# A change to a kernel

A Trainium2 kernel in raw Bass. Each change is traced through the code before it is run; then its result is given, and at the end why.

## The inputs

From the reference program:

~~~python
D_MODEL = 1024
BATCH = 1
SEQ = 1024
DEPTH = 2
DEC_BATCH = 1
DEC_SEQ = 64
PAST_LEN = 512
CHUNK = 64
QBLK = 128
N_A = DEPTH // 2
N_B = DEPTH - N_A
H_A = 8
DK_A = 64
DV_A = 2 * DK_A
QA = H_A * 2 * DK_A
H_B = 16
KV_B = 4
G_B = H_B // KV_B
DH_B = 64
D_FF = 2816
CONV_W = 3
PLE_DIM = 256
N_BUCKETS = 32
MAX_DIST = 128
EPS = 1e-6
NEG = -1e30
kernel_name = "yoco_diffattn_fox_stream_step"
_drawn_inputs = setup_inputs
def setup_inputs(seed: int = 0) -> dict:
    key = jax.random.key(seed)
    ks = jax.random.split(key, 32)
    def nrm(k, shape, scale):
        return jax.random.normal(k, shape, jnp.float32) * scale
    D = D_MODEL
    return {
        'x_prompt': nrm(ks[0], (BATCH, SEQ, D), 1.0),
        'x_sample': nrm(ks[1], (DEC_BATCH, DEC_SEQ, D), 1.0),
        'p_prompt': nrm(ks[2], (DEPTH, BATCH, SEQ, PLE_DIM), 1.0),
        'p_sample': nrm(ks[3], (DEPTH, DEC_BATCH, DEC_SEQ, PLE_DIM), 1.0),
        'cache_a_k': nrm(ks[4], (N_A, DEC_BATCH, H_A, PAST_LEN, 2 * DK_A), 1.0),
        'cache_a_v': nrm(ks[5], (N_A, DEC_BATCH, H_A, PAST_LEN, DV_A), 1.0),
        'cache_b_k': nrm(ks[6], (DEC_BATCH, KV_B, PAST_LEN, DH_B), 1.0),
        'cache_b_v': nrm(ks[7], (DEC_BATCH, KV_B, PAST_LEN, DH_B), 1.0),
        'cache_b_logf': jax.nn.log_sigmoid(nrm(ks[8], (DEC_BATCH, H_B, PAST_LEN), 1.0) + 2.0),
        'state_ffn_conv': nrm(ks[9], (DEPTH, DEC_BATCH, CONV_W - 1, 2 * D_FF), 1.0),
        'attn_norm': 1.0 + nrm(ks[10], (DEPTH, D), 0.01),
        'w_qkv_a': nrm(ks[11], (N_A, D, 3 * QA), D ** -0.5),
        'lambda_qk': nrm(ks[12], (N_A, 4, DK_A), 0.1),
        'subln_a': 1.0 + nrm(ks[13], (N_A, DV_A), 0.01),
        'w_o_a': nrm(ks[14], (N_A, H_A * DV_A, D), (H_A * DV_A) ** -0.5),
        'rel_bias': nrm(ks[15], (N_BUCKETS, H_A), 0.5),
        'kv_norm': 1.0 + nrm(ks[16], (D,), 0.01),
        'w_kvf_b': nrm(ks[17], (D, 2 * KV_B * DH_B + H_B), D ** -0.5),
        'b_f': 2.0 + nrm(ks[18], (H_B,), 0.1),
        'w_q_b': nrm(ks[19], (N_B, D, H_B * DH_B), D ** -0.5),
        'w_o_b': nrm(ks[20], (N_B, H_B * DH_B, D), (H_B * DH_B) ** -0.5),
        'ffn_norm': 1.0 + nrm(ks[21], (DEPTH, D), 0.01),
        'w_ffn_in': nrm(ks[22], (DEPTH, D, 2 * D_FF), D ** -0.5),
        'ffn_conv_w': nrm(ks[23], (DEPTH, CONV_W, 2 * D_FF), CONV_W ** -0.5),
        'ffn_conv_b': nrm(ks[24], (DEPTH, 2 * D_FF), 0.01),
        'w_ffn_out': nrm(ks[25], (DEPTH, D_FF, D), D_FF ** -0.5),
        'ple_norm': 1.0 + nrm(ks[26], (DEPTH, D), 0.01),
        'w_ple_gate': nrm(ks[27], (DEPTH, D, D), D ** -0.5),
        'w_ple_proj': nrm(ks[28], (DEPTH, PLE_DIM, D), PLE_DIM ** -0.5),
        'final_norm': 1.0 + nrm(ks[29], (D,), 0.01),
    }
def setup_inputs(seed=0):
    import zlib
    import numpy as np
    out = dict(_drawn_inputs(seed))
    spreads = {}
    factors = {'cache_b_logf': 28.199,
     'attn_norm': 4.536,
     'subln_a': 7.956,
     'kv_norm': 23.065,
     'ffn_norm': 5.054,
     'ffn_conv_b': 7.19,
     'ple_norm': 64.0,
     'final_norm': 34.438,
     'cache_a_k': 8.0,
     'cache_a_v': 8.0,
     'cache_b_k': 3.498,
     'cache_b_v': 5.118,
     'b_f': 3.295}
    for name, (base, spread) in spreads.items():
        noise = np.random.default_rng([zlib.crc32(name.encode()), seed]).standard_normal(out[name].shape)
        drawn = base * np.exp(spread * noise) if base else spread * noise
        out[name] = __import__('jax').numpy.asarray(drawn.astype(out[name].dtype))
    for name, factor in factors.items():
        out[name] = (out[name] * factor).astype(out[name].dtype)
    return out
~~~

## The kernel

This version passes the check below. Parts that the changes do not touch are left out, as marked.

~~~python
from contextlib import ExitStack
import numpy as np
import concourse.bass as bass
from concourse import mybir
F32 = mybir.dt.float32
F32R = mybir.dt.float32r
ALU = mybir.AluOpType
ACT = mybir.ActivationFunctionType
AX = mybir.AxisListType
P = 128
D = 1024
KT = D // P
TP, TS = 1024, 64
T = TP + TS
PAST = 512
# ... lines 16 to 19 left out
HB, KVB, DHB = 16, 4, 64
# ... lines 21 to 24 left out
SEGS = [(0, 384), (384, 384), (768, 320)]
BLOCKS = [(128 * b, 128) for b in range(8)] + [(T - 128, 128)]
NK = TP + PAST + TS
RELW = 384
CHUNK = 1024
A_CHUNKS, A_JOBS = 8, 6 * 2 + 2 * 11
F_UNIT = (4, 8)
F_OUT = (2, 22)
F_GROUPS = NFF // 2
# ... lines 34 to 36 left out
B_CHUNKS, B_JOBS = 4, 2 * 2 + 2 * 11
# ... lines 38 to 52 left out
def groups_of(kind, t):
    if t < 8:
        blocks = [(128 * b, b, 0) for b in range(t + 1)]
    else:
        blocks = [(128 * b, 9 + b, 0) for b in range(4)] + [(PAST + TS - 128, 8, 64)]
    size = 4 if kind == "A" else 2
    return [blocks[a:a + size] for a in range(0, len(blocks), size)]
# ... lines 60 to 64 left out
ADDS = {"A": 0, "F0": 96, "B": 96 + 24 * F_GROUPS, "F1": 192 + 24 * F_GROUPS}
GS = {"A": group_starts("A"), "B": group_starts("B")}
NG = {k: v[-1] for k, v in GS.items()}
# ... lines 68 to 74 left out
def program(nc, x_prompt, x_sample, p_prompt, p_sample, cache_a_k, cache_a_v, cache_b_k, cache_b_v,
# ... lines 76 to 81 left out
    with ctx:
        base = (nc.sbuf_base + 63) // 64 * 64
        names = [0]
        def place(word, shape, dt=F32):
            names[0] += 1
            return nc.alloc_sbuf_tensor_at(f"t{names[0]}", shape, dt, offset=base + 4 * word).ap()
# ... lines 88 to 107 left out
        rz = small[:, 48:56]
# ... lines 109 to 117 left out
        pick = small[:, 32:48]
        S0 = C0 + 1600
# ... lines 120 to 129 left out
        N0 = S0 + 14944
# ... lines 131 to 140 left out
        act_hi = place(S0, [P, 2, T], F32R)
        act_lo = place(S0 + 2 * T, [P, 2, T], F32R)
        O0 = S0 + 4 * T + 2 * PAST
        o_raw = place(O0, [P, 2, T])
        V0 = O0 + 2 * T
        v_a = place(V0, [P, 9, 2, P], F32R)
        PA = V0 + 2304
        p_a = [place(PA + 4096 * s, [P, 2, 1024]) for s in range(2)]
# ... lines 149 to 159 left out
        osq = place(PA + 8064 + T, [P, P])
        END = PA + 8192 + T
# ... lines 162 to 174 stand in the diff
        ff_lo = [place(S0 + 4 * T * b + 2 * T, [P, 2, T], F32R) for b in range(2)]
        ubuf = [place(S0 + 8 * T + 1096 * s, [P, T + 4]) for s in range(2)]
# ... lines 177 to 186 left out
        F0 = S0 + 6784 + NK
        fb = [place(F0 + T * s, [16, T]) for s in range(6)]
        c_first = place(F0 + T, [16, NK], F32R)
# ... lines 190 to 196 stand in the diff
        rel_dram = nc.dram_tensor("rel_rows_dram", [P, 8, RELW], F32, kind="Internal")
        def sem(name):
# ... lines 199 to 207 left out
        gemm_done, chunk_done = sem("gemm_done"), sem("chunk_done")
        sq_done, acc_done, mean_done, rstd_done = sem("sq_done"), sem("acc_done"), sem("mean_done"), sem("rstd_done")
        hn_done, hh_done, hl_done = sem("hn_done"), sem("hh_done"), sem("hl_done")
        q_high, qkv_kept = sem("q_high"), sem("qkv_kept")
# ... lines 212 to 215 left out
        t_done, t_high, t_free = sem("t_done"), sem("t_high"), sem("t_free")
        s_done, max_done, exp_done = sem("s_done"), sem("max_done"), sem("exp_done")
        rz_done, ratio_done, diff_done = sem("rz_done"), sem("ratio_done"), sem("diff_done")
        pv_done, o_done, osq_done, orstd_done, on_done = sem("pv_done"), sem("o_done"), sem("osq_done"), sem("orstd_done"), sem("on_done")
        ot_done, ot_kept = sem("ot_done"), sem("ot_kept")
        act_high, act_low = sem("act_high"), sem("act_low")
        add_done = sem("add_done")
# ... lines 223 to 230 left out
        pick_made, gates_cleared, q_paired, picked = sem("pick_made"), sem("gates_cleared"), sem("q_paired"), sem("picked")
        scaled0, scaled1 = sem("scaled0"), sem("scaled1")
        o_half, o_first = sem("o_half"), sem("o_first")
# ... lines 234 to 240 left out
        def reg(i, per, const):
            return i * per + const
        def unit_counts(kind, i, u):
            if kind == "A":
                return dict(
                    first=isinstance(i, int) and u == 0, s=lambda k: reg(i, 36, 18 * u + k), n=lambda k: reg(i, 18, 9 * u + k),
                    T=lambda k: reg(i, 2 * T_A, T_A * u + 8 + k), H=lambda k: reg(i, 2 * H_A_, H_A_ * u + 2 + k),
                    V=lambda k: reg(i, 2 * NG["A"], NG["A"] * u + k))
            t0, h0, v0, nb = 8 * T_A + T_KVF, 8 * H_A_, 8 * NG["A"], NG["B"]
            return dict(
                first=False, b=lambda k: reg(i, 18, 9 * u + k), s=lambda k: reg(i, 36, 144 + 18 * u + k), n=lambda k: reg(i, 18, 72 + 9 * u + k),
                T=lambda k: reg(i, T_B, t0 + 4 + nb * u + k), H=lambda k: reg(i, T_B, h0 + 4 + nb * u + k),
                V=lambda k: reg(i, 2 * nb, v0 + nb * u + k))
        block = ctx.enter_context(nc.Block())
        @block.sync
        def _(sp):
# ... lines 257 to 274 left out
            def rows_chunk(c, i, per, w, r0, half):
                dst = w_raw[c % 2][:, :].rearrange("p (k n) -> p k n", n=512)
                src = w.rearrange("(k p) n -> p k n", p=P)[:, bass.ds(r0, 2), 512 * half:512 * half + 512]
# ... lines 278 to 326 left out
        def _(pool):
# ... lines 328 to 333 left out
            def split(slot, loads, before, c):
# ... lines 335 to 337 left out
                pool.tensor_tensor(w_hi[slot], w_raw[slot], zero.broadcast_to([P, CHUNK]), ALU.add).then_inc(w_high, 1)
# ... lines 339 to 350 left out
        def _(pe):
# ... lines 352 to 355 left out
            def column_jobs(c, i, per, before=None, first_h=None, segments=(0, 1, 2)):
                slot = c % 2
                if 0 in segments:
                    pe.wait_ge(w_split, reg(i, per, c + 1))
                for s in segments:
                    a, n = SEGS[s]
                    if before is not None:
                        before(s)
                    for k in range(KT):
                        if first_h is not None:
                            pe.wait_ge(hl_done, first_h + KT * s + k + 1)
                        m = three(ps[:, s, 0:n], w_hi[slot][:, 128 * k:128 * k + 128],
# ... lines 368 to 374 stand in the diff
                    for n in range(4):
                        for s, (a, w) in enumerate(SEGS):
# ... lines 377 to 382 stand in the diff
                                m = three(out, w_hi[slot][:, cc:cc + 128], w_lo[slot][:, cc:cc + 128],
                                          hi[:, k, a:a + w], lo[:, k, a:a + w], k == 0, k == 1)
                            m.then_inc(gemm_done if j % 12 < 11 else chunk_done, 1)
            def norm(n):
# ... lines 387 to 389 left out
                for s, (a, w) in enumerate(SEGS):
# ... lines 391 to 415 left out
            def transposes(srcs, index, freed, bank):
                if not (isinstance(freed, int) and freed == 0):
                    pe.wait_ge(t_free, freed)
                for b, src in enumerate(srcs):
                    rows = src.shape[0]
                    m = pe.transpose(ps[:, bank, 128 * b:128 * b + rows], src, ident[0:rows, 0:rows])
                m.then_inc(t_done, 1)
            def scores_a(t, m, uc):
# ... lines 424 to 427 left out
                lo, hi = 64 * m, 64 * m + 64
# ... lines 429 to 446 left out
            def next_queries(uc, following, t):
                if following is not None and 9 <= t <= 11:
                    c, i, per = following
                    column_jobs(c, i, per, lambda s: pe.wait_ge(exp_done, uc["s"](17 if s < 2 else 18)),
                                segments=(t - 9,))
            def attention_a(uc, following):
                def values(t, g):
                    k = GS["A"][t] + g
                    if g == 0 and (t or not uc["first"]):
                        pe.wait_ge(o_done, uc["n"](t))
                    pe.wait_ge(t_free, uc["T"](k + 1))
                    groups = groups_of("A", t)
                    for b, (_, vi, r) in enumerate(groups[g]):
                        v = vc[r:P, vi - 9] if vi >= 9 else v_a[r:P, vi]
                        for part in (aT_hi, aT_lo):
                            mm = pe.matmul(ps[:, 6, 0:256], part[r:P, k % 2, 128 * b:128 * b + 128],
                                           v.rearrange("p a d -> p (a d)"), start=g == 0 and b == 0 and part is aT_hi,
                                           stop=g == len(groups) - 1 and b == len(groups[g]) - 1 and part is aT_lo,
                                           skip_group_check=True)
                    mm.then_inc(pv_done, 1)
                for t in range(13):
                    u, v = t - 2, t - 3
                    groups = groups_of("A", u) if 0 <= u <= 8 else []
# ... lines 470 to 486 left out
            def turn_output(t, uc):
                pe.wait_ge(on_done, uc["n"](t + 1))
                if t or not uc["first"]:
                    pe.wait_ge(ot_kept, uc["n"](t))
                pe.transpose(ps[:, 7, 0:P], otok[t % 2][:, :], ident[:, :]).then_inc(ot_done, 1)
            def scores_b(t, m, uc):
                e = 2 * t + m
                if e >= 2:
                    pe.wait_ge(exp_done, uc["s"](e - 1))
                a, b = columns(t)
                width, first = (128 * (t + 1), 0) if t < 8 else (PAST + TS, TP)
                for c0 in range(0, width, 512):
                    c1 = min(c0 + 512, width)
                    out = psf[:, 1024 * m + c0:1024 * m + c1]
                    pe.matmul(out, q_both[:, m, a:b], k_twice[:, first + c0:first + c1], start=True, stop=False,
                              skip_group_check=True)
                    pe.matmul(out, q_pick[:, m, a:b], k_gates[:, first + c0:first + c1], start=False, stop=c1 < width,
                              skip_group_check=True)
                w = 128 if t < 8 else TS
                pe.matmul(psf[:, 1024 * m + width - w:1024 * m + width], ident_r[:, :], causal_r[:, P - w:P], start=False,
                          stop=True, skip_group_check=True).then_inc(s_done, 1)
            def attention_b(uc, following):
                def values(t, g):
                    k = GS["B"][t] + g
                    if g == 0:
                        pe.wait_ge(o_done, uc["n"](max(t - 1, 0)))
                    pe.wait_ge(t_free, uc["T"](k + 1))
                    groups = groups_of("B", t)
                    for b, (_, vi, r) in enumerate(groups[g]):
                        for part in (bT_hi, bT_lo):
                            mm = pe.matmul(ps[:, 6 + t % 2, 0:256], v_both[r:P, vi, :],
                                           part[r:P, k % 2, 256 * b:256 * b + 256],
                                           start=g == 0 and b == 0 and part is bT_hi,
# ... lines 520 to 547 stand in the diff
                    uc = unit_counts("A", i, u)
                    tb = T_A * u
                    jobs = 9 * u
                    def bank_free(part):
                        return lambda s: pe.wait_ge(qkv_kept, reg(i, 18, jobs + 3 * part + s - 2))
                    def free(k):
                        return reg(i, 2 * T_A, max(tb + k - 1, 0))
                    if u == 0:
                        column_jobs(0, i, A_CHUNKS, None, 0 if first else None)
                    if u == 0 and not first:
                        pe.wait_ge(add_done, reg(i, 24, 0))
# ... lines 559 to 563 left out
                    pe.wait_ge(w_split, reg(i, A_CHUNKS, c + 1))
                    for s, (a, n) in enumerate(SEGS):
# ... lines 566 to 571 left out
                        if s == 0:
                            pe.wait_ge(qkv_kept, reg(i, 18, jobs + 6))
                            for g in range(3):
                                transposes([raw[:, a0:a0 + 128] for a0, _ in BLOCKS[4 * g:4 * g + 4]], g, free(2 + g),
                                           4 + g % 2)
                    pe.wait_ge(qkv_kept, reg(i, 18, jobs + 9))
                    for g in range(3):
                        transposes([raw[:, a0:a0 + 128] for a0, _ in BLOCKS[4 * g:4 * g + 4]], g, free(5 + g),
                                   4 + (g + 1) % 2)
                    pe.wait_ge(k_low, reg(i, 6, 3 * u + 3))
# ... lines 582 to 589 stand in the diff
                pair_a(i, False)
            def ffn(l):
                c0 = at[f"F{l}"][0]
                u0, a0 = 3 * NU * l, ADDS[f"F{l}"]
# ... lines 594 to 641 left out
            c0, _ = at["K"]
# ... lines 643 to 649 left out
            cb = at["B"][0]
            def group_b(i, first):
                tb = 8 * T_A + T_KVF
                for u in range(2):
                    uc = unit_counts("B", i, u)
                    if u == 0:
                        column_jobs(cb, i, B_CHUNKS, None, 96 if first else None)
                        pe.wait_ge(add_done, reg(i, 24, ADDS["B"]))
# ... lines 658 to 660 left out
                                [kdup[:, 8, :]] if g == 2 else [kdup[:, 9 + b, :] for b in range(4)])
                            transposes(srcs, g, reg(i, T_B, tb + g - 1), 4 + g % 2)
                        pe.wait_ge(t_free, reg(i, T_B, tb + 4))
# ... lines 664 to 675 stand in the diff
            ffn(1)
            ple(1)
            norm(7)
            for b, (a0, _) in enumerate(BLOCKS):
# ... lines 680 to 689 left out
        def _(act):
# ... lines 691 to 728 left out
            for b in range(9):
                if b >= 2:
                    act.wait_ge(x_turned, 2 * (b - 1))
                rows, src = (P, x_prompt[0, 128 * b:128 * b + 128, :]) if b < 8 else (TS, x_sample[0])
                act.dma_start(xtok[b % 2][0:rows, :], src).then_inc(tok_loaded[b % 2], 16)
                if b == 1:
                    act.wait_ge(consts_loaded, 112)
                    act.activation(ident_r, ident, ACT.Copy).then_inc(setup_a, 1)
                    act.activation(causal_r, causal_in, ACT.Copy).then_inc(setup_a, 1)
                    act.wait_ge(setup_v, 2)
                    act.activation(lexp, lsum, ACT.Exp).then_inc(setup_a, 1)
                    for h in range(8):
                        act.wait_ge(rel_made, h + 1)
                        act.activation(rel_rows[:, h, :], ps[:, h, 0:RELW], ACT.Copy).then_inc(rel_copied, 1)
# ... lines 743 to 747 left out
            def high(kind, t, g, uc, th):
                k, per = GS[kind][t] + g, 128 if kind == "A" else 256
                n = per * len(groups_of(kind, t)[g])
                act.wait_ge(t_done, uc["T"](k + 1))
                if k >= 2:
                    act.wait_ge(pv_done, uc["V"](k - 1))
                act.activation(th[:, k % 2, 0:n], ps[:, 4 + k % 2, 0:n], ACT.Copy).then_inc(t_high, 1)
            def exponentials(t, m, uc, probs):
# ... lines 756 to 762 stand in the diff
                    u, v = t - 2, t - 4
                    if v >= 0:
                        c = 2 * (v % 4)
                        act.wait_ge(o_done, uc["n"](v + 1))
                        act.activation(osq, otok[v % 2], ACT.Square, scale=rz[:, c:c + 1],
# ... lines 768 to 772 left out
                        act.activation(root, root, ACT.Exp, scale=-0.5).then_inc(orstd_done, 1)
# ... lines 774 to 776 left out
                        act.wait_ge(v_stored, uc["k_stored"])
                        act.wait_ge(v_low, uc["v"])
# ... lines 779 to 822 stand in the diff
                    act.activation(q_hi[:, a:a + n], ps[:, s, 0:n], ACT.Copy, scale=0.125).then_inc(q_high, 1)
            act.wait_ge(hl_done, 24)
            act.wait_ge(rel_stored, 16)
            act.preload_act_table_set("natural_log_exp_and_others")
            with act.Fori(0, 4) as i:
                for u in range(2):
# ... lines 829 to 832 left out
                    act.dma_start(kc_raw, cache_a_k[0, 0].rearrange("h (b p) d -> h p b d", p=P)[bass.ds(head, 1)]
# ... lines 834 to 838 left out
                    for g in range(2):
                        act.wait_ge(t_done, uc["T"](g + 1 - 8))
                        act.activation(kc_hi[:, 256 * g:256 * g + 256], ps[:, 4 + g, 0:256], ACT.Copy).then_inc(t_high, 1)
                    act.wait_ge(bias_masked, reg(i, 2, u + 1))
                    act.activation(bias_hi, bias_raw, ACT.Copy).then_inc(side_high, 1)
                    act.activation(vc[:, :, 0, :], vc_raw, ACT.Copy).then_inc(side_high, 1)
                    for s, (a, n) in enumerate(SEGS):
                        act.wait_ge(qkv_kept, reg(i, 18, 9 * u + 3 + s + 1))
                        act.activation(k_hi[:, a:a + n], raw[:, a:a + n], ACT.Copy).then_inc(k_high, 1)
                    act.wait_ge(t_free, uc["T"](5 - 8))
                    for dram, rows, blk in ((a_k_p, (0, P), slice(0, 8)), (a_k_s, (64, P), slice(8, 9))):
                        act.dma_start(head_rows(dram[0, 0], head, blk), ktok[rows[0]:rows[1], blk, :]).then_inc(k_stored, 16)
                    act.wait_ge(t_free, uc["T"](0))
# ... lines 852 to 859 stand in the diff
                def high(i, per, tile, buf, kt):
                    act.wait_ge(ff_made, reg(i, per, tile + 1))
                    act.activation(ff_hi[buf][:, kt, :], ffr[:, 0:T], ACT.Copy).then_inc(ff_high, 1)
                def up(c, g, i, j, buf, first=False):
                    for q in range(4):
                        unit = u0 + 4 * j[1] + q
                        ub = ubuf[q % 2]
                        for s in range(3):
# ... lines 868 to 870 left out
                            if s < 2:
                                a, n = SEGS[s]
                                act.activation(ub[:, 2 + a:2 + a + n], ps[:, s, 0:n], ACT.Copy).then_inc(u_kept, 1)
                            else:
# ... lines 875 to 883 left out
                                act.activation(ub[:, 1028:1028 + TS], ps[:, 2, 256:320], ACT.Copy).then_inc(u_kept, 1)
# ... lines 885 to 947 left out
            act.dma_start(b_lf_p[0], fb[5][:, 0:TP]).then_inc(lf_stored, 16)
            act.dma_start(b_lf_s[0], fb[5][:, TP:T]).then_inc(lf_stored, 16)
# ... lines 950 to 952 left out
            for dst in (c_first, k_gates[64:80, :]):
                act.activation(dst[:, 0:TP], fb[0][:, 0:TP], ACT.Copy, scale=-1.0).then_inc(c_high, 1)
                act.activation(dst[:, TP:NK], fb[3][:, 0:PAST + TS], ACT.Copy, scale=-1.0).then_inc(c_high, 1)
# ... lines 956 to 962 left out
            cb, gb = at["B"]
            with act.Fori(0, 4) as i:
# ... lines 965 to 969 left out
                act.dma_start(vb_raw[:, 0:8, :], head_rows(b_v_p[0], i, slice(0, 8))).then_inc(side_loaded, 16)
                act.dma_start(vb_raw[64:P, 8:9, :], head_rows(b_v_s[0], i, slice(8, 9))).then_inc(side_loaded, 16)
# ... lines 972 to 978 stand in the diff
                            q = act.activation(q_both[0:64, m, a:a + n], ps[64 * m:64 * m + 64, s, 0:n], ACT.Copy, scale=0.125)
                        q.then_inc(q_high, 1)
                        act.wait_ge(q_high, reg(i, 6, 24 + 3 * u + s + 1))
                        act.activation(q_pick[0:64, :, a:a + n], q_both[0:64, :, a:a + n].bitcast(F32), ACT.Copy)\
                           .then_inc(q_paired, 1)
                    if u == 0:
                        act.wait_ge(side_loaded, reg(i, 144, 8 * 48 + 144))
                        for rows, blk in VB_PARTS:
                            v = act.activation(v_both[rows, blk, 0:64], vb_raw[rows, blk, :], ACT.Copy)
                        v.then_inc(side_high, 1)
                        for g, (k0, n) in enumerate(K_GROUPS):
# ... lines 990 to 996 stand in the diff
            ple(1, 6)
            squares(7, ple_added, 24, 3)
            for s in range(3):
                root(7, s)
            for b, (a0, _) in enumerate(BLOCKS):
# ... lines 1002 to 1009 left out
        def _(dve):
# ... lines 1011 to 1015 left out
            def add_rows(c, g, i, per_c, per_g, between=None):
                for j in range(24):
# ... lines 1018 to 1024 left out
                    dve.tensor_tensor(xs, xs, ps[:, 4 + j % 4, 0:w], ALU.add).then_inc(add_done, 1)
# ... lines 1026 to 1033 left out
            def normalise(n, last=False):
                st, col = STATS[n], NORMS[n][0]
                def low(j):
                    k, (a, w) = j % KT, SEGS[j // KT]
                    dve.wait_ge(hh_done, 24 * n + j + 1)
                    dve.tensor_tensor(h_lo[:, k, a:a + w], hn[j % 5][:, 0:w], h_hi[:, k, a:a + w].bitcast(F32),
                                      ALU.subtract).then_inc(hl_done, 1)
# ... lines 1041 to 1083 left out
            def low(kind, t, g, uc, th, tl):
                k, per = GS[kind][t] + g, 128 if kind == "A" else 256
                n = per * len(groups_of(kind, t)[g])
                dve.wait_ge(t_high, uc["H"](k + 1))
                dve.tensor_tensor(tl[:, k % 2, 0:n], ps[:, 4 + k % 2, 0:n], th[:, k % 2, 0:n].bitcast(F32),
                                  ALU.subtract).then_inc(t_free, 1)
            def maximum(t, m, uc):
                n = 128 * (t + 1) if t < 8 else PAST + TS
                col = 2 * (t % 2) + m
                dve.wait_ge(s_done, uc["s"](2 * t + m + 1))
                dve.tensor_reduce(negmax[:, col:col + 1], psf[:, 1024 * m:1024 * m + n], AX.X, ALU.max,
                                  negate=True).then_inc(max_done, 1)
            def attention_a(uc, tile):
                def difference(t):
                    n = 128 * (t + 1) if t < 8 else PAST + TS
                    z, c = 2 * (t % 2), 2 * (t % 4)
                    probs = p_a[t % 2]
# ... lines 1101 to 1103 left out
                    dve.scalar_tensor_tensor(ratio[:, t % 2:t % 2 + 1], zsum[:, z:z + 1], rz[:, c + 1:c + 2], nlam,
                                             ALU.mult, ALU.mult).then_inc(ratio_done, 1)
                    dve.wait_ge(ratio_done, uc["n"](t + 1))
                    dve.scalar_tensor_tensor(probs[:, 0, 0:n], probs[:, 1, 0:n], ratio[:, t % 2:t % 2 + 1],
                                             probs[:, 0, 0:n], ALU.mult, ALU.add).then_inc(diff_done, 1)
                for t in range(13):
# ... lines 1110 to 1112 left out
                    if v >= 0:
                        c = 2 * (v % 4)
                        dve.wait_ge(orstd_done, uc["n"](v + 1))
                        dve.tensor_scalar(otok[v % 2], otok[v % 2], orstd[:, v % 2:v % 2 + 1], rz[:, c:c + 1],
                                          ALU.mult, ALU.mult).then_inc(on_done, 1)
# ... lines 1118 to 1121 left out
                    if t <= 8:
                        maximum(t, 1, uc)
                    if v >= 0:
                        dve.wait_ge(ot_done, uc["n"](v + 1))
                        a, b = (128 * v, 128 * v + 128) if v < 8 else (TP, T)
                        dve.tensor_scalar(o_raw[:, tile, a:b], ps[:, 7, P - (b - a):P], gsub, None,
                                          ALU.mult).then_inc(ot_kept, 1)
                    u = t - 3
                    if 0 <= u <= 8:
                        dve.wait_ge(pv_done, uc["V"](GS["A"][u + 1]))
                        if u >= 2:
                            dve.wait_ge(ot_done, uc["n"](u - 1))
# ... lines 1134 to 1139 stand in the diff
                    a, b = (128 * u, 128 * u + 128) if u < 8 else (TP, T)
                    skip = 128 - (b - a)
                    for m in range(2):
                        o = o_rawb[64 * m:64 * m + 64, tile, a:b]
                        last = dve.tensor_tensor(o, o, ps[64:128, 6 + u % 2, 128 * m + skip:128 * m + 128], ALU.add)
                    last.then_inc(o_done, 1)
# ... lines 1146 to 1179 stand in the diff
                    uc = unit_counts("A", i, u)
                    def keep_raw(part):
                        for s, (a, n) in enumerate(SEGS):
                            wait_column_job(3 * u + part, 6 * u + 2 * part, i, A_CHUNKS, A_JOBS, s)
                            if part == 2 and s == 0:
                                dve.wait_ge(t_done, uc["T"](5 - 8))
                                dve.wait_ge(k_high, reg(i, 6, 3 * u + 3))
                            dve.tensor_copy(raw[:, a:a + n], ps[:, s, 0:n]).then_inc(qkv_kept, 1)
                    def keep_turned(k0, dst):
                        for g in range(3):
                            n = 4 if g < 2 else 1
                            dve.wait_ge(t_done, uc["T"](k0 + g + 1 - 8))
# ... lines 1192 to 1204 left out
                    for s, (a, n) in enumerate(SEGS):
# ... lines 1206 to 1208 left out
                    keep_turned(2, ktok)
                    keep_raw(2)
# ... lines 1211 to 1219 stand in the diff
                c0, g0 = at[f"F{l}"]
                u0, f0 = NU * l, NFF * l
# ... lines 1222 to 1224 left out
                def low(i, per, tile, buf, kt):
                    dve.wait_ge(ff_high, reg(i, per, tile + 1))
                    dve.tensor_tensor(ff_lo[buf][:, kt, :], ffr[:, 0:T], ff_hi[buf][:, kt, :].bitcast(F32),
                                      ALU.subtract).then_inc(ff_low, 1)
                def filter_step(q, i, j, step):
# ... lines 1230 to 1235 left out
                    if step == 0:
                        dve.wait_ge(u_kept, reg(i, 12 * j[0], 3 * unit + 3))
                        dve.tensor_scalar(ub[:, 1026:1028], two_columns(cw, n + 176), 1.0, None, ALU.mult).then_inc(pad_done, 1)
                        for kind, a in ((0, TP), (1, T + 2)):
                            dve.tensor_scalar(two_columns(tail, n + 88 * kind), ub[:, a:a + 2], 1.0, None,
                                              ALU.mult).then_inc(tail_set, 1)
                    elif step == 1:
                        dve.wait_ge(pad_done, reg(i, 4 * j[0], unit + 1))
                        dve.tensor_scalar(dst, ub[:, 2:T + 4], col(88), col(132), ALU.mult, ALU.add).then_inc(conv_step, 1)
                    elif step == 2:
                        dve.wait_ge(conv_step, reg(i, 12 * j[0], 3 * unit + 1))
                        dve.scalar_tensor_tensor(dst, ub[:, 1:T + 3], col(44), dst, ALU.mult, ALU.add).then_inc(conv_step, 1)
                    else:
                        dve.wait_ge(conv_step, reg(i, 12 * j[0], 3 * unit + 2))
                        dve.scalar_tensor_tensor(dst, ub[:, 0:T + 2], col(0), dst, ALU.mult, ALU.add).then_inc(conv_step, 1)
# ... lines 1251 to 1346 left out
            dve.tensor_tensor(fb[5], fb[4], fb[5], ALU.mult).then_inc(lf_step_v, 1)
            dve.scalar_tensor_tensor(fb[1], fb[1], 0.0, fb[2], ALU.is_equal, ALU.mult).then_inc(lf_step_v, 1)
# ... lines 1349 to 1353 left out
            dve.tensor_copy(lcat[:, PAST:PAST + TS], fb[5][:, TP:T]).then_inc(lf_step_v, 1)
# ... lines 1355 to 1364 left out
            dve.scalar_tensor_tensor(k_gates[96:112, 0:TP], fb[0][:, 0:TP], -1.0, c_first[:, 0:TP].bitcast(F32), ALU.mult,
                                     ALU.subtract).then_inc(c_low, 1)
            dve.scalar_tensor_tensor(k_gates[96:112, TP:NK], fb[3][:, 0:PAST + TS], -1.0, c_first[:, TP:NK].bitcast(F32),
                                     ALU.mult, ALU.subtract).then_inc(c_low, 1)
# ... lines 1369 to 1371 left out
            dve.tensor_tensor(pick, ident[:, 64:80], ident[:, 96:112], ALU.add).then_inc(pick_made, 1)
            dve.wait_ge(pick_made, 1)
            dve.wait_ge(kv_stored, 256)
            cb, gb = at["B"]
# ... lines 1376 to 1385 stand in the diff
                            q = dve.scalar_tensor_tensor(q_both[64:P, m, a:a + n], ps[64 * m:64 * m + 64, s, 0:n], 0.125,
                                                         q_both[0:64, m, a:a + n].bitcast(F32), ALU.mult, ALU.subtract)
                        q.then_inc(qkv_kept, 1)
                    if u == 0:
                        dve.wait_ge(side_high, reg(i, 1, 17))
                        for rows, blk in VB_PARTS:
                            v = dve.tensor_tensor(v_both[rows, blk, 64:P], vb_raw[rows, blk, :],
                                                  v_both[rows, blk, 0:64].bitcast(F32), ALU.subtract)
                        v.then_inc(side_low, 1)
                        for g, (k0, n) in enumerate(K_GROUPS):
                            dve.wait_ge(t_high, uc["H"](g + 1 - 4))
# ... lines 1397 to 1403 stand in the diff
            ple(1, 6)
            norm(7, last=True)
# ... lines 1406 to 1411 left out
def two_columns(buf, n):
    return buf[:, bass.ds(n, 2, step=44)]
def head_rows(dram, head, blocks):
    v = dram[bass.ds(head, 1)].rearrange("a t d -> (a t) d")
# ... lines 1416 to 1436 left out
def kernel(**inputs):
# ... lines 1438 to 1443 left out
    for name, a in given.items():
        arrays[f"in_{name}"] = a
        args.append(nc.dram_tensor(f"in_{name}", a.shape, mybir.dt.from_np(a.dtype), kind="ExternalInput").ap())
    for n, shape in enumerate(_OUTS):
        args.append(nc.dram_tensor(f"out_{n}", shape, F32, kind="ExternalOutput").ap())
# ... lines 1449 to 1451 left out
~~~

## The check

Each version is built for the chip and then run in the instruction-level simulator with its race detector on. The run must end, and the outputs must be finite and agree with the reference within bounds. A version can fail by a data race, a semaphore race, a deadlock, NaN or inf, wrong values, a read of memory that it has not written, or a refusal by the build. The simulator fills memory that was never written with NaN and refuses most reads of bytes that still belong to an earlier tile. The race detector takes semaphore waits and drains, with what follows from them, as order. Queue order serves between TensorE's matmuls and transposes, except in the row-tile case below; on another engine it does not order a compute instruction's write after an earlier compute instruction's read, whatever the distance. It also counts as data races, when nothing orders them, two engines on one PSUM bank and 32-partition quadrant, reads included; two matmuls from different row tiles of one tiling mode into one bank and quadrant; and two Pool instructions in which different Q7 cores both read or both write the same 16 partitions, the cores being counted from each operand's start partition. A wait on an engine's compute instruction covers its earlier compute instructions. Most reads of SBUF or PSUM bytes last written under another tensor's name are refused, padding included.

## Change 1, to the kernel above

~~~diff
--- before.py
+++ after.py
@@ -162,13 +162,14 @@
         q_both = place(S0, [P, 2, T], F32R)
         q_pick = place(S0 + 2 * T, [P, 2, T], F32R)
         k_twice = place(S0 + 4 * T, [P, NK], F32R)
-        vb_raw = place(S0 + 4 * T + NK, [P, 13, DHB])
         k_gates = place(S0 + 6784, [P, NK], F32R)
         v_both = place(S0 + 6784 + NK, [P, 13, P], F32R)
         PB = S0 + 6784 + NK + 13 * P
         bT_hi = place(PB, [P, 2, 512], F32R)
         bT_lo = place(PB + 1024, [P, 2, 512], F32R)
-        p_b = [place(PB + 2048 + 2048 * s, [P, 2, 1024]) for s in range(2)]
+        p_b = [[place(PB + 2048 + 2048 * s + 1024 * m, [P, 1024]) for m in range(2)] for s in range(2)]
+        p_b.append([place(S0 + 4 * T + NK, [P, 768]), place(PB + 6144 + 2 * T, [P, 768])])
+        vb_raw = place(PB + 4096, [P, 13, DHB])
         kdup = place(PB + 2048, [P, 13, P])
         o_rawb = place(PB + 6144, [P, 2, T])
         ff_hi = [place(S0 + 4 * T * b, [P, 2, T], F32R) for b in range(2)]
@@ -190,7 +191,7 @@
         lcat = place(N0 + 2 * T, [16, PAST + TS])
         yb = place(H0, [P, KT, T])
         ytok = [place(S0 + 1024 * s, [P, D]) for s in range(2)]
-        assert 4 * max(END, N0 + 4 * T, PB + 6144 + 2 * T) + base <= nc.sbuf_usable_end, (
+        assert 4 * max(END, N0 + 4 * T, PB + 6144 + 2 * T + 768) + base <= nc.sbuf_usable_end, (
             4 * max(END, N0 + 4 * T) + base, nc.sbuf_usable_end)
         ps = ctx.enter_context(nc.psum_tensor("ps", [P, 8, 512], F32))
         psf = ps[:, :, :].rearrange("p a b -> p (a b)")
@@ -368,7 +369,7 @@
                                   w_lo[slot][:, 128 * k:128 * k + 128], h_hi[:, k, a:a + n], h_lo[:, k, a:a + n],
                                   k == 0, k == KT - 1)
                     m.then_inc(gemm_done if s < 2 else chunk_done, 1)
-            def row_jobs(c, i, per, hi, lo, freed, jobs_before, always=False):
+            def row_jobs(c, i, per, hi, lo, freed, jobs_before, always=False, ready=None):
                 for half in range(2):
                     slot = (c + half) % 2
                     pe.wait_ge(w_split, reg(i, per, c + half + 1))
@@ -377,6 +378,8 @@
                             j = 12 * half + 3 * n + s
                             if j >= 4 or always:
                                 pe.wait_ge(freed, jobs_before(j - 3))
+                            if ready is not None and j < 3:
+                                ready(s)
                             out = ps[:, 4 + j % 4, 0:w]
                             for k in range(2):
                                 cc = 512 * k + 128 * n
@@ -520,28 +523,33 @@
                                            stop=g == len(groups) - 1 and b == len(groups[g]) - 1 and part is bT_lo,
                                            skip_group_check=True)
                     mm.then_inc(pv_done, 1)
+                order = [(t, g) for t in range(9) for g in range(len(groups_of("B", t)))]
                 def turn(t, g):
                     k = GS["B"][t] + g
-                    transposes([p_b[t % 2][:, m, c:c + 128] for c, _, _ in groups_of("B", t)[g] for m in range(2)], k,
+                    if k >= 2:
+                        values(*order[k - 2])
+                    transposes([p_b[t % 3][m][:, c:c + 128] for c, _, _ in groups_of("B", t)[g] for m in range(2)], k,
                                uc["T"](k - 1), 4 + k % 2)
                 for t in range(12):
+                    if t in (0, 3, 6):
+                        pe.wait_ge(qkv_kept, uc["q_low"][t // 3])
+                        pe.wait_ge(q_paired, uc["q_paired"][t // 3])
                     u = t - 2
                     groups = len(groups_of("B", u)) if 0 <= u <= 8 else 0
+                    if t <= 8:
+                        scores_b(t, 0, uc)
                     if groups:
                         pe.wait_ge(scaled0, uc["b"](u + 1))
                         pe.wait_ge(scaled1, uc["b"](u + 1))
                     for g in range(min(groups, 2)):
                         turn(u, g)
                     if t <= 8:
-                        scores_b(t, 0, uc)
+                        scores_b(t, 1, uc)
                     next_queries(uc, following, t)
                     for g in range(2, groups):
-                        values(u, g - 2)
                         turn(u, g)
-                    if t <= 8:
-                        scores_b(t, 1, uc)
-                    for g in range(max(groups - 2, 0), groups):
-                        values(u, g)
+                for t, g in order[-2:]:
+                    values(t, g)
             norm(0)
             def pair_a(i, first):
                 for u in range(2):
@@ -582,8 +590,8 @@
                     pe.wait_ge(side_low, reg(i, 4, 2 * u + 1))
                     uc["v_low"], uc["side_low"] = reg(i, 2, u + 1), reg(i, 4, 2 * u + 2)
                     attention_a(uc, (3, i, A_CHUNKS) if u == 0 else None)
-                pe.wait_ge(act_low, reg(i, 2, 2))
-                row_jobs(6, i, A_CHUNKS, act_hi, act_lo, add_done, lambda k: reg(i, 24, k))
+                row_jobs(6, i, A_CHUNKS, act_hi, act_lo, add_done, lambda k: reg(i, 24, k),
+                         ready=lambda s: pe.wait_ge(act_low, reg(i, 6, 2 * s + 2)))
             pe.wait_ge(setup_v, 5)
             pair_a(0, True)
             with pe.Fori(1, 4) as i:
@@ -664,12 +672,11 @@
                         pe.wait_ge(side_low, reg(i, 1, 17))
                         if first:
                             pe.wait_ge(c_low, 2)
-                    pe.wait_ge(qkv_kept, reg(i, 6, 72 + 3 * u + 3))
-                    pe.wait_ge(q_paired, reg(i, 6, 3 * u + 3))
                     pe.wait_ge(picked, reg(i, 2, u + 1))
+                    uc["q_low"], uc["q_paired"] = [[reg(i, 6, c + 3 * u + s + 1) for s in range(3)] for c in (72, 0)]
                     attention_b(uc, (cb + 1, i, B_CHUNKS) if u == 0 else None)
-                pe.wait_ge(act_low, reg(i, 2, 10))
-                row_jobs(cb + 2, i, B_CHUNKS, act_hi, act_lo, add_done, lambda k: reg(i, 24, ADDS["B"] + k))
+                row_jobs(cb + 2, i, B_CHUNKS, act_hi, act_lo, add_done, lambda k: reg(i, 24, ADDS["B"] + k),
+                         ready=lambda s: pe.wait_ge(act_low, reg(i, 6, 26 + 2 * s)))
             group_b(0, True)
             with pe.Fori(1, 4) as i:
                 group_b(i, False)
@@ -756,7 +763,7 @@
                 n = 128 * (t + 1) if t < 8 else PAST + TS
                 col = 2 * (t % 2) + m
                 act.wait_ge(max_done, uc["s"](2 * t + m + 1))
-                act.activation(probs[:, m, 0:n], psf[:, 1024 * m:1024 * m + n], ACT.Exp,
+                act.activation(probs[:, 0:n], psf[:, 1024 * m:1024 * m + n], ACT.Exp,
                                bias=negmax[:, col:col + 1], accum_out=zsum[:, col:col + 1]).then_inc(exp_done, 1)
             def attention_a(uc):
                 for t in range(13):
@@ -779,44 +786,55 @@
                     if t <= 8:
                         if t >= 2:
                             act.wait_ge(t_done, uc["T"](GS["A"][u + 1]))
-                        exponentials(t, 0, uc, p_a[t % 2])
+                        exponentials(t, 0, uc, p_a[t % 2][:, 0])
                     for g in range(len(groups_of("A", u)) if 0 <= u <= 8 else 0):
                         high("A", u, g, uc, aT_hi)
                     if t <= 8:
-                        exponentials(t, 1, uc, p_a[t % 2])
+                        exponentials(t, 1, uc, p_a[t % 2][:, 1])
+                    if uc["tile"] == 1 and t >= 10:
+                        outputs_high(t - 10, uc, o_raw)
             def attention_b(uc):
+                def output(u):
+                    a, b = (128 * u, 128 * u + 128) if u < 8 else (TP, T)
+                    skip = 128 - (b - a)
+                    act.wait_ge(pv_done, uc["V"](GS["B"][u + 1]))
+                    for m in range(2):
+                        o = act.activation(o_rawb[64 * m:64 * m + 64, uc["tile"], a:b],
+                                           ps[0:64, 6 + u % 2, 128 * m + skip:128 * m + 128], ACT.Copy)
+                    o.then_inc(o_half, 1)
                 for t in range(12):
                     u, v = t - 2, t - 3
                     groups = len(groups_of("B", u)) if 0 <= u <= 8 else 0
-                    for g in range(min(groups, 2)):
-                        high("B", u, g, uc, bT_hi)
-                    if groups > 2:
-                        act.wait_ge(t_done, uc["T"](GS["B"][u + 1]))
+                    if groups:
+                        high("B", u, 0, uc, bT_hi)
                     if t <= 8:
-                        exponentials(t, 0, uc, p_b[t % 2])
+                        exponentials(t, 0, uc, p_b[t % 3][0])
+                    if groups > 1:
+                        high("B", u, 1, uc, bT_hi)
+                    if 1 <= v <= 7:
+                        output(v)
                     if 1 <= t <= 9:
                         w = t - 1
                         n = 128 * (w + 1) if w < 8 else PAST + TS
                         c = 2 * (w % 4) + 1
+                        probs = p_b[w % 3][1][:, 0:n]
                         act.wait_ge(rz_done, uc["n"](w + 1))
-                        act.activation(p_b[w % 2][:, 1, 0:n], p_b[w % 2][:, 1, 0:n], ACT.Copy,
-                                       scale=rz[:, c:c + 1]).then_inc(scaled1, 1)
+                        act.activation(probs, probs, ACT.Copy, scale=rz[:, c:c + 1]).then_inc(scaled1, 1)
+                    if t <= 8:
+                        exponentials(t, 1, uc, p_b[t % 3][1])
                     for g in range(2, groups):
                         high("B", u, g, uc, bT_hi)
-                    if t <= 8:
-                        exponentials(t, 1, uc, p_b[t % 2])
-                    if v >= 0:
-                        act.wait_ge(pv_done, uc["V"](GS["B"][v + 1]))
-                        a, b = (128 * v, 128 * v + 128) if v < 8 else (TP, T)
-                        skip = 128 - (b - a)
-                        for m in range(2):
-                            o = act.activation(o_rawb[64 * m:64 * m + 64, uc["tile"], a:b],
-                                               ps[0:64, 6 + v % 2, 128 * m + skip:128 * m + 128], ACT.Copy)
-                        o.then_inc(o_half, 1)
-            def outputs_high(made, i, const, src):
-                act.wait_ge(made, reg(i, 18, const))
+                    if uc["tile"] == 1 and t >= 10:
+                        outputs_high(t - 10, uc, o_rawb)
+                    if v in (0, 8):
+                        output(v)
+                if uc["tile"] == 1:
+                    outputs_high(2, uc, o_rawb)
+            def outputs_high(s, uc, src):
+                a, n = SEGS[s]
+                act.wait_ge(uc["made"], uc["n"](3 * s + 3))
                 for k in range(2):
-                    act.activation(act_hi[:, k, :], src[:, k, :], ACT.Copy).then_inc(act_high, 1)
+                    act.activation(act_hi[:, k, a:a + n], src[:, k, a:a + n], ACT.Copy).then_inc(act_high, 1)
             def q_parts(c, g, i, per_c, per_g):
                 for s, (a, n) in enumerate(SEGS):
                     wait_column_job(c, g, i, per_c, per_g, s)
@@ -852,8 +870,8 @@
                     act.activation(v_a[:, :, 0, :], vtok, ACT.Copy).then_inc(v_high, 1)
                     for dram, rows, blk in ((a_v_p, (0, P), slice(0, 8)), (a_v_s, (64, P), slice(8, 9))):
                         act.dma_start(head_rows(dram[0, 0], head, blk), vtok[rows[0]:rows[1], blk, :]).then_inc(v_stored, 16)
+                    uc["tile"], uc["made"] = u, ot_kept
                     attention_a(uc)
-                outputs_high(ot_kept, i, 18, o_raw)
             def ffn(l):
                 c0, g0 = at[f"F{l}"]
                 u0, f0 = NU * l, NFF * l
@@ -972,7 +990,7 @@
                 act.dma_start(vb_raw[:, 9:13, :], head_rows(cache_b_v[0], i, slice(0, 4))).then_inc(side_loaded, 16)
                 for u in range(2):
                     uc = unit_counts("B", i, u)
-                    uc["tile"] = u
+                    uc["tile"], uc["made"] = u, o_done
                     for s, (a, n) in enumerate(SEGS):
                         wait_column_job(cb + u, gb + 2 * u, i, B_CHUNKS, B_JOBS, s)
                         for m in range(2):
@@ -990,7 +1008,6 @@
                             act.wait_ge(t_done, uc["T"](g + 1 - 4))
                             act.activation(k_twice[:, k0:k0 + n], ps[:, 4 + g % 2, 0:n], ACT.Copy).then_inc(t_high, 1)
                     attention_b(uc)
-                outputs_high(o_done, i, 90, o_rawb)
             squares(5, add_done, ADDS["B"] + 72, 3)
             norm_high(5)
             ffn(1)
@@ -1134,6 +1151,12 @@
                         dve.tensor_copy(otok[u % 2], ps[:, 6, 0:P]).then_inc(o_first, 1)
                         dve.wait_ge(o_first, uc["n"](u + 1))
                         dve.tensor_tensor(otok[u % 2], otok[u % 2], ps[:, 6, P:256], ALU.add).then_inc(o_done, 1)
+                    if tile == 1 and t >= 10:
+                        outputs_low(t - 10, uc, o_raw)
+            def pick_heads(h):
+                for m in range(2):
+                    p = dve.tensor_copy(q_pick[64:P, m, :], pick[64:P, bass.ds(h + m, 1)].broadcast_to([64, T]))
+                p.then_inc(picked, 1)
             def attention_b(uc, tile):
                 def output(u):
                     dve.wait_ge(o_half, uc["b"](u + 1))
@@ -1146,34 +1169,43 @@
                 for t in range(12):
                     u, v, w = t - 2, t - 3, t - 1
                     groups = len(groups_of("B", u)) if 0 <= u <= 8 else 0
+                    if t <= 8:
+                        maximum(t, 0, uc)
                     if 0 <= w <= 8:
                         z, c = 2 * (w % 2), 2 * (w % 4)
                         dve.wait_ge(exp_done, uc["s"](2 * w + 2))
                         dve.reciprocal(rz[:, c:c + 2], zsum[:, z:z + 2]).then_inc(rz_done, 1)
-                    for g in range(min(groups, 2)):
-                        low("B", u, g, uc, bT_hi, bT_lo)
-                    if t <= 8:
-                        maximum(t, 0, uc)
+                    if groups:
+                        low("B", u, 0, uc, bT_hi, bT_lo)
                     if 0 <= w <= 8:
                         n = 128 * (w + 1) if w < 8 else PAST + TS
+                        probs = p_b[w % 3][0][:, 0:n]
                         dve.wait_ge(rz_done, uc["n"](w + 1))
-                        dve.tensor_scalar(p_b[w % 2][:, 0, 0:n], p_b[w % 2][:, 0, 0:n], rz[:, c:c + 1], None,
-                                          ALU.mult).then_inc(scaled0, 1)
+                        dve.tensor_scalar(probs, probs, rz[:, c:c + 1], None, ALU.mult).then_inc(scaled0, 1)
+                    if groups > 1:
+                        low("B", u, 1, uc, bT_hi, bT_lo)
+                    if t <= 8:
+                        maximum(t, 1, uc)
                     for g in range(2, groups):
                         low("B", u, g, uc, bT_hi, bT_lo)
-                    if t <= 8:
-                        maximum(t, 1, uc)
                     if v >= 0:
                         output(v)
+                    if tile == 0 and t == 10:
+                        pick_heads(uc["picks"])
+                    if tile == 1 and t >= 10:
+                        outputs_low(t - 10, uc, o_rawb)
+                if tile == 1:
+                    outputs_low(2, uc, o_rawb)
             def q_low(c, g, i, count):
                 for s, (a, n) in enumerate(SEGS):
                     dve.wait_ge(q_high, reg(i, 6, count + s + 1))
                     dve.scalar_tensor_tensor(q_lo[:, a:a + n], ps[:, s, 0:n], 0.125, q_hi[:, a:a + n].bitcast(F32),
                                              ALU.mult, ALU.subtract).then_inc(qkv_kept, 1)
-            def outputs_low(i, const, src):
+            def outputs_low(s, uc, src):
+                a, n = SEGS[s]
                 for k in range(2):
-                    dve.wait_ge(act_high, reg(i, 2, const + k + 1))
-                    dve.tensor_tensor(act_lo[:, k, :], src[:, k, :], act_hi[:, k, :].bitcast(F32),
+                    dve.wait_ge(act_high, uc["high"](2 * s + k + 1))
+                    dve.tensor_tensor(act_lo[:, k, a:a + n], src[:, k, a:a + n], act_hi[:, k, a:a + n].bitcast(F32),
                                       ALU.subtract).then_inc(act_low, 1)
             with dve.Fori(0, 4) as i:
                 for u in range(2):
@@ -1211,9 +1243,9 @@
                     keep_turned(5, vtok)
                     dve.wait_ge(v_high, reg(i, 2, u + 1))
                     dve.tensor_tensor(v_a[:, :, 1, :], vtok, v_a[:, :, 0, :].bitcast(F32), ALU.subtract).then_inc(v_low, 1)
+                    uc["high"] = lambda k: reg(i, 6, k)
                     attention_a(uc, u)
                     dve.wait_ge(v_stored, reg(i, 64, 32 * u + 32))
-                outputs_low(i, 0, o_raw)
                 add_rows(6, 12, i, A_CHUNKS, A_JOBS)
             norm(1)
             def ffn(l):
@@ -1376,10 +1408,9 @@
             with dve.Fori(0, 4) as i:
                 for u in range(2):
                     uc = unit_counts("B", i, u)
-                    for m in range(2):
-                        p = dve.tensor_copy(q_pick[64:P, m, :],
-                                            pick[64:P, bass.ds(reg(i, 4, 2 * u + m), 1)].broadcast_to([64, T]))
-                    p.then_inc(picked, 1)
+                    uc["picks"], uc["high"] = reg(i, 4, 2), lambda k: reg(i, 6, 24 + k)
+                    if u == 0:
+                        pick_heads(reg(i, 4, 0))
                     for s, (a, n) in enumerate(SEGS):
                         dve.wait_ge(q_high, reg(i, 6, 24 + 3 * u + s + 1))
                         for m in range(2):
@@ -1397,7 +1428,6 @@
                             dve.tensor_tensor(k_gates[0:64, k0:k0 + n], ps[0:64, 4 + g % 2, 0:n],
                                               k_twice[0:64, k0:k0 + n].bitcast(F32), ALU.subtract).then_inc(t_free, 1)
                     attention_b(uc, u)
-                outputs_low(i, 8, o_rawb)
                 add_rows(cb + 2, gb + 4, i, B_CHUNKS, B_JOBS)
             norm(5)
             ffn(1)
~~~

### Trace

**Step 1. The hunks, in order.**
- Layout: `p_b` becomes three slots of two tensors, and slot 2 has 768 columns. `vb_raw` moves to PB+4096. The space assert grows by 768 words.
- `row_jobs`: new `ready(s)` callback for j < 3, on banks 4 to 6.
- PE `attention_b`: `values` lags two groups inside `turn`. Per-segment waits on `qkv_kept` and `q_paired` sit at t = 0, 3, 6. `scores_b(t, 0)` and `scores_b(t, 1)` move earlier.
- PE `pair_a`: one `act_low` wait becomes one per segment, with 6 counts per i.
- PE `group_b`: the waits for all three segments of `qkv_kept` and `q_paired` are removed. Lists `q_low` and `q_paired` are added.
- ACT: `exponentials` takes a per-m tensor. `output` becomes a function, still per block of queries; `outputs_high` is per segment and moved into `attention_a` and `attention_b`.
- DVE: `pick_heads` is hoisted to t = 10 of tile 0. `outputs_low` is per segment. `low` and `maximum` are reordered.

**Step 2. Space and overlap.** T = 1088 and NK = 1600, so PB = S0+10048. The new end is S0+10048+6144+2176+768 = S0+19136. N0+4T = S0+19296 is already larger, so the assert's maximum does not grow. Slot 2, m=0 runs S0+5952 to S0+6720, below `k_gates` at S0+6784. Slot 2 serves t = 2, 5, 8 with widths 384, 768, 576, all within 768. Slot 2, m=1 starts at PB+8320, just where `o_rawb` ends. Closed.

**Step 3. `vb_raw` over slot 1.** It covers PB+4096 to PB+4928, inside `p_b[1][0]`. DVE reads it before `side_low`, and PE waits `side_low` 17 in u = 0 before any scores, so `exponentials(1, 0)` comes after that read. For i = 0 it also overlies `fb[5]` (S0+13824 to S0+14912), which two DMAs store from. Whether the load waits for `lf_stored` stands in omitted lines, so it is not decided here.

**Step 4. `row_jobs` in A.** Job s waits `act_low` at 6i+2s+2. DVE increments twice per segment, at t = 10, 11, 12, making 6 per i. ACT's `outputs_high(2)` waits `ot_kept` at 18i+9+9, which DVE reaches with v = 8 at t = 12, before its `outputs_low`. There is no cycle. Job 2 on bank 6 and job 3 on bank 7 follow the s = 2 wait, which is after the last reads of both banks. The B constants 26+2s equal 24+2s+2. Closed.

**Step 5. The lagged `values`: can it deadlock?** GS["B"] is 0, 1, 2, 4, 6, 9, 12, 16, 20, 23. `output(0)` on ACT ends t = 3 and waits for group 0's values, issued in `turn` k = 2 at PE t = 4. Before that, PE needs `exp_done` 7 (`exponentials(3, 0)`, done at ACT t = 3), and `scaled0` and `scaled1` 3, both given at t = 3 before `output(0)`. It proceeds. In the middle, `output(3)` at t = 6 needs group 5, issued in `turn` k = 7, which is u = 4, g = 1, at PE t = 6 and before `scores_b(6, 1)`. At the end, groups 21 and 22 come from the tail loop, and `values(8, 0)` waits `o_done` for output 6 only. ACT's `output(8)` then follows. No cycle.

**Step 6. Probability slots.** `exponentials(t, m)` overwrites what `turn(t-3, ...)` read. Those transposes are issued at PE step t-1, before `scores_b(t, m)`, whose `s_done` leads to `max_done`. A wait on an engine's compute instruction covers its earlier compute instructions, so the order holds. `zsum` has two slots: ACT waits `rz_done` w+1 before scaling, which covers the reuse at the next step.

**Step 7. `pick_heads` at t = 10, tile 0.** It overwrites `q_pick[64:P]`. `maximum(8, 1)` on DVE waited `s_done` for the last score, so PE's reads are over. The heads are 4i+2 and 4i+3, and `picked` reaches 2i+2. Correct, and it also means that PE's u = 1 wait on `picked` is met early, so it orders nothing about the u = 1 queries.

**Step 8. The per-segment query waits.** SEGS split as blocks 0-2, 3-5 and 6-8, so for the contents of `q_both` and `q_pick`, waiting at t = 0, 3, 6 is enough. The removed waits guarded something else too: the PSUM banks of the query projection. `column_jobs` writes `ps[:, s, 0:n]`, that is banks 0, 1, 2 for s = 0, 1, 2. `scores_b` writes `psf[:, 1024 * m + c0:...]`, so m = 0 starts in bank 0 and m = 1 starts at word 1024, which is bank 2.

Does anything hold `scores_b(0, 1)` until bank 2's segment has been read? Its own wait is `if e >= 2`; with e = 1 there is none. At t = 0, u = -2, so `groups` is 0 and neither `scaled` wait nor `turn` lies between. The only waits are `q_low[0]` and `q_paired[0]`, for segment 0.

**Step 9. Unit 0 first.** For u = 0 PE also waits `side_low` at reg(i, 1, 17). DVE increments it after its three `qkv_kept` instructions, so that wait covers all of them. Each of those waited `q_high`, after ACT's read of the bank. Unit 0 is safe.

**Step 10. Unit 1.** The `side_low` wait is indented under `if u == 0`. The segments for u = 1 were computed in `next_queries` at t = 9, 10, 11 of unit 0, segment 2 into bank 2, columns 0:320. Entering u = 1, i = 0, PE passes `picked` >= 2, then waits `qkv_kept` >= 72+3+0+1 = 76 and `q_paired` >= 4. At that point ACT's `q_both[0:64, m, a:a + n]` copies from `ps[64 * m:..., 2, 0:320]` and DVE's `scalar_tensor_tensor` on the same bank may still be ahead. PE issues `scores_b(0, 0)` into bank 0 (safe, segment 0 kept), then `scores_b(0, 1)` with `start=True` into bank 2, columns 0:128, all 128 partitions.

The counts that would cover these reads are `qkv_kept` 78 (t = 6) and, transitively, `exp_done` for e = 2 onward; both come later on PE. Nothing orders the write against the two reads. The PSUM page says a matmul write against a ScalarE or VectorE read in one bank and quadrant is a collision, and the check counts it as a data race. It recurs for every i. In time too, ACT and DVE still have segments 1 and 2 to process after segment 0, so queries of blocks 6 to 8 would also be spoiled.

**Step 11. Bank 1.** `scores_b(t, 0)` reaches bank 1 at t = 4, after `exp_done` waits whose ACT and DVE predecessors include all query parts. Only bank 2 is exposed.

**Step 12. Weighing.** Layout, counts and progress hold as far as printed, with the `fb[5]` overlap undecided and of the same kind. The unordered write of `scores_b(0, 1)` in unit 1 against the segment 2 reads of bank 2 is independent of schedule for a detector that follows semaphore order. Wrong values would be its consequence, met later. The forecast is a data race.

Verdict before the run: it fails with a data race (chance of passing: 4 in 100).

### Result

The version failed with a data race.

~~~text
PsumBankConflict: PSUM bank conflict (core 0): Activation READ(ps) and the earlier PE WRITE(ps) both use PSUM bank 2, partitions 0-31, and nothing orders them: the earlier instruction is PE instruction #10948 and engine Activation is only synchronized with PE instructions through #10942.
Prior Instruction I-7049 :  PE Matmult out=[dt.float32@ps_set+1024:[[4096, 128], [1, 128]]] in=[dt.float32r@t17_65_set:[[128, 128], [1, 128]], dt.float32r@t11_59_set:[[128, 128], [1, 128]]] start_tensor_calc=False stop_tensor_calc=True tile_size=(128, 128) tile_position=(0, 0)  update:S[s_done]++1
Current Instruction I-13050 : ACT Activation wait:S[chunk_done]>=R[Activation_tmp_13047] out=[dt.float32r@t65_113_set+768:[[2176, 64], [1, 320]]] in=[dt.float32@ps_set+1024:[[4096, 64], [1, 320]], 0, 0.125, 0] func=ActivationFunctionType.Copy 
~~~

## Trying a fix

Step 10 found it: PE #10948 is the last matmul of `scores_b(0, 1)`, at `ps` word 1024, bank 2; the Activation reads 320 columns there into offset 768, segment 2. The repair needs `qkv_kept` for segment 2 before that score, covering both engines' reads.

~~~diff
--- before.py
+++ after.py
@@ -545,4 +545,6 @@
                         turn(u, g)
                     if t <= 8:
+                        if t == 0:
+                            pe.wait_ge(qkv_kept, uc["q_low"][2])
                         scores_b(t, 1, uc)
                     next_queries(uc, following, t)
~~~

The segment 2 increment of `qkv_kept` follows DVE's bank 2 reads, and DVE first waited `q_high`, which follows ACT's. Both engines finish their query parts before `attention_b` and need no score for them, so the wait cannot close a cycle. `scores_b(0, 0)` still starts after segment 0. Space and counts do not change. The remaining risk is a later fault this one hid, likely around reused buffers whose waits stand in left-out lines. Chance of passing: 85 in 100.

The patched version passed the check.

The run confirms the cause and that the added wait closes the race; the patched version was not run on a chip. The patch cures the fault. It gives up part of the overlap: `scores_b(0, 1)` and all later PE work wait for segment 2's query reads, so the `qkv_kept` waits at t = 3 and 6 are now redundant. In unit 1 `scores_b(0, 0)` still needs only segment 0, and the `q_paired` waits stay per segment. In unit 0 the `side_low` wait already covers the query reads of all three segments. No other printed place needs the same mend.

## Why change 1 failed

The deciding rule is on the PSUM page of the Trainium skill: TensorE writing while another engine reads one bank and quadrant raises `PSUM_COLLISION`. Before the change, the `qkv_kept` wait for all three segments ahead of `attention_b` kept the two apart. A chip could be harmed too: if the write comes first, `start=True` overwrites queries not yet copied (not run).

The trace in hindsight. The forecast before the run was right, and by the true cause. Steps 8 and 10 decided it. One detail of step 10 goes too far: `scores_b(0, 1)` writes only columns 0:128 of bank 2, which hold the queries of block 6, and the next score there waits for `exp_done`, so the queries of blocks 7 and 8 would not be overwritten. Only reads that collide with the write could return wrong values for them. The forecast does not rest on it. Step 3 rested on left-out lines: `vb_raw` over `fb[5]` was left open. The patched version keeps that layout and passes, so under the check it is ordered; the chip is not settled by that. The lagged `values`, the third slot and the per-segment `act_low` waits also stand in the patched version.

To carry over. When one wait for all segments is split so that each segment is awaited at first use, check also which PSUM banks and quadrants the early work touches, at whatever columns: the old wait may have been what kept that work apart from other engines' accesses to later segments' results there.
